# A change to a kernel

A Trainium2 kernel in raw Bass. Each change is traced through the code before it is run; then its result is given, and at the end why.

## The inputs

From the reference program:

~~~python
D_MODEL = 1024
BATCH = 1
SEQ = 512
DEPTH = 1
CHUNK = 64
SB_BLOCK = 128
SB_HEADS = 8
SB_HEAD_DIM = 64
SB_WIDTH = SB_HEADS * SB_HEAD_DIM
RET_HEADS = 8
RET_QK_DIM = 64
RET_V_DIM = 128
RET_QK_WIDTH = RET_HEADS * RET_QK_DIM
RET_V_WIDTH = RET_HEADS * RET_V_DIM
IN_COLS = 3 * SB_WIDTH + 2 * RET_QK_WIDTH + 2 * RET_V_WIDTH
N_BRANCHES = 2
ROPE_BASE = 10000.0
N_GROUPS = 4
EXPERTS_PER_GROUP = 4
N_EXPERTS = N_GROUPS * EXPERTS_PER_GROUP
TOP_K_IN_GROUP = 2
D_FF_EXPERT = 512
EPS = 1e-6
HEAD_DIM = 64
MIX_WIDTH = D_MODEL
N_HEADS_A = (MIX_WIDTH // 2) // HEAD_DIM
N_HEADS_B = (MIX_WIDTH // 2) // HEAD_DIM
D_NOPE = HEAD_DIM
D_ROPE = HEAD_DIM // 2
KV_RANK = 2 * HEAD_DIM
V_DIM = HEAD_DIM
IDX_HEADS = 8
IDX_DIM = HEAD_DIM
TOPK_MAX = 256
Q_BLOCK = 128
DILATED_PATTERNS = ((128, 1), (512, 4), (2048, 16))
CROSS_HEADS = 4
CROSS_HEAD_DIM = D_MODEL // CROSS_HEADS
MEM_TOKENS = 256
D_FF = 4 * D_MODEL
ROPE_THETA = 10000.0
NORM_EPS = 1e-6
_drawn_inputs = setup_inputs
def setup_inputs(seed=0):
    out = dict(first_inputs(seed))
    for name, value in second_inputs(seed + 1).items():
        if name != "x":
            out[name + "_2"] = value
    return out
def setup_inputs(seed=0):
    import zlib
    import numpy as np
    out = dict(_drawn_inputs(seed))
    spreads = {}
    factors = {'b_gate': 3.686,
     'ret_norm_g': 3.066,
     'b_group_router': 3.861,
     'b_expert_router': 4.508,
     'norm_mix_g_2': 3.004,
     'kv_norm_g_2': 8.0,
     'norm_cross_g_2': 8.0,
     'norm_mem_g_2': 8.0,
     'norm_mlp_g_2': 9.664,
     'norm_final_g_2': 7.425}
    for name, (base, spread) in spreads.items():
        noise = np.random.default_rng([zlib.crc32(name.encode()), seed]).standard_normal(out[name].shape)
        drawn = base * np.exp(spread * noise) if base else spread * noise
        out[name] = __import__('jax').numpy.asarray(drawn.astype(out[name].dtype))
    for name, factor in factors.items():
        out[name] = (out[name] * factor).astype(out[name].dtype)
    return out
~~~

## The kernel

This version passes the check below. Parts that the changes do not touch are left out, as marked.

~~~python
import numpy as np
import concourse.bass as bass
from concourse import mybir
F32 = mybir.dt.float32
FR = mybir.dt.float32r
I32 = mybir.dt.int32
U32 = mybir.dt.uint32
ACT = mybir.ActivationFunctionType
ALU = mybir.AluOpType
AX = mybir.AxisListType
P = 128
D = 1024
S = 512
KT = D // P
TB = S // P
HEADS = 8
HD = 64
RV = 128
NG, NE = 4, 16
NR = NG + NE
FF = 512
MEM = 256
CH_HEADS, CH_DIM = 4, 256
TOPK = min(256, S // 4)
# ... lines 25 to 29 left out
RING = 2
MOE_RING = 12
PAIRS = NE // 2
SEG = {512: 0, 384: 512, 128: 896, 256: 1024}
SPAN = 1280
COLS = {}
# ... lines 36 to 38 left out
    COLS[_name] = _at
    _at += _n
N_COLS = _at
# ... lines 42 to 49 left out
FIRST_CHUNK, FIRST_TILE = {}, {}
_c = _t = 0
for _name, _n in LAYERS:
    FIRST_CHUNK[_name], FIRST_TILE[_name] = _c, _t
# ... lines 54 to 58 left out
def build(nc, d, stop=None):
    BASE = 16512
    def at(name, kb, shape, dt=F32):
        return nc.alloc_sbuf_tensor_at(name, shape, dt, offset=BASE + int(kb * 1024))
# ... lines 63 to 69 left out
    x_hi = at("x_hi", 48, [P, KT, S], FR)
    x_lo = at("x_lo", 64, [P, KT, S], FR)
    y_hi = at("y_hi", 80, [P, KT, S], FR)
    y_lo = at("y_lo", 96, [P, KT, S], FR)
# ... lines 74 to 77 left out
    ones = at("ones", 129.5, [P, P])
    before = at("before", 130, [P, P])
# ... lines 80 to 83 left out
    cols = at("cols", 138.5, [P, N_COLS])
    def col(name, i=0):
        return cols[:, COLS[name] + i:COLS[name] + i + 1]
    psum = nc.alloc_psum_tensor("psum", [P, 8, 512], F32)
# ... lines 88 to 91 left out
    tile_done = sem("tile_done")
    bank_free = sem("bank_free")
    consts_landed = sem("consts_landed")
    def load_chunk(sp, c, i=0):
# ... lines 96 to 100 left out
    def split_hi(act, c, tiles_before, i=0, ti=0):
        if c >= N_CHUNKS:
            return
        if c >= RING:
            act.wait_ge(tile_done, tiles_before + ti)
        act.wait_ge(raw_landed[c % RING], 16 * (c // RING + 1) + 16 * i)
        act.activation(w_hi[c % RING][:, :], raw[c % RING][:, :], ACT.Copy).then_inc(hi_ready, 1)
# ... lines 108 to 124 left out
    def dense_sync(sp, name):
        n, k = turns(name)
        c0 = FIRST_CHUNK[name]
        loop(sp, n, lambda i: [load_chunk(sp, c0 + 4 + b, i) for b in range(k)])
    def dense_pool(pool, name, after=None):
        n, k = turns(name)
        c0 = FIRST_CHUNK[name]
        def body(i):
            for b in range(k):
                if after:
                    after(pool, i, b)
                split_lo(pool, c0 + 2 + b, i)
        loop(pool, n, body)
    def dense_act(act, name, evac=None, between=None):
        n, k = turns(name)
        c0, t0, per = FIRST_CHUNK[name], FIRST_TILE[name], per_chunk(name)
# ... lines 141 to 156 left out
    def dense_vector(dve, name, evac):
        n, k = turns(name)
        t0, per = FIRST_TILE[name], per_chunk(name)
        assert n == 1 or (k * per) % 4 == 0
        dve.wait_ge(bank_free, t0 + 4)
        def body(i):
            for j in range(k * per):
                evac(dve, i, j, (t0 + j) % 4)
        loop(dve, n, body)
# ... lines 166 to 169 left out
    def dense_pe(pe, name, ah, al, n_tok=S, kts=KT, token_major=False, between=None,
                 norm=None):
        n, k = turns(name)
        c0, t0, per = FIRST_CHUNK[name], FIRST_TILE[name], per_chunk(name)
        def body(i):
            for b in range(k):
# ... lines 176 to 178 left out
                pe.wait_ge(lo_ready, c0 + b + 1 + k * i)
                for m in range(per):
                    j = per * b + m
                    bank = (t0 + j) % 4
                    pe.wait_ge(bank_free, t0 + j + 1 + k * per * i)
                    for kt in range(kts):
                        if norm and j == 0:
                            norm.wait_split(pe, kt + 1)
# ... lines 187 to 190 left out
                        else:
                            mm = three_pass(pe, psum[:, bank, 0:n_tok], wh[:, m, kt, :], wl[:, m, kt, :],
                                            ah[:, kt, 0:n_tok], al[:, kt, 0:n_tok], kt == 0, kt == kts - 1)
                    mm.then_inc(tile_done, 1)
        if between:
            body(0)
            between()
# ... lines 198 to 203 stand in the diff
    class Norm:
        def __init__(self, tag, x, gain, temps_kb, n_tok=S, hi=None, lo=None, out=None, bank=0,
                     rstd_kb=None, y_kb=None, sums=True):
            self.x, self.gain, self.n, self.hi, self.lo, self.out, self.bank = x, gain, n_tok, hi, lo, out, bank
# ... lines 208 to 226 left out
        def act(self, act, arrived):
            self.act_sum(act, arrived)
            self.act_split(act)
        def vector(self, dve, arrived):
# ... lines 231 to 236 stand in the diff
                if kt >= 2:
                    act.wait_ge(n_added, add0 + kt - 1)
                act.activation(self.sq[kt % 2][:, :], self.x[:, kt, :], ACT.Square).then_inc(n_squared, 1)
            if meanwhile:
                meanwhile()
            if root:
                self.act_root(act)
        def act_root(self, act):
            act.wait_ge(n_summed, self.u + 1)
            act.activation(self.rms[:, :], psum[:, self.bank, 0:self.n], ACT.Sqrt, scale=1.0 / D, bias=col("eps"))\
               .then_inc(n_rooted, 1)
        def act_split(self, act):
            if self.hi is not None:
                for kt in range(KT):
# ... lines 251 to 268 stand in the diff
        def vector_split(self, dve, ready=None):
            if ready:
# ... lines 271 to 273 left out
            def low(kt):
                dve.wait_ge(n_high, self.s + kt + 1)
                dve.tensor_tensor(self.lo[:, kt, :], self.y[kt % 3][:, :], self.hi[:, kt, :].bitcast(F32),
                                  ALU.subtract).then_inc(n_low, 1)
# ... lines 278 to 287 left out
        def pe(self, pe):
            pe.wait_ge(n_added, (KT - 1) * (self.u + 1))
            pe.matmul(psum[:, self.bank, 0:self.n], ones[:, :], self.sum[:, :], start=True, stop=True)\
              .then_inc(n_summed, 1)
    dve_step = sem("dve_step")
    steps = {"dve": 0}
    def link(dve, ins):
# ... lines 295 to 306 stand in the diff
    x_landed = [sem(f"x_landed{g}") for g in range(4)]
    norm1 = Norm("norm1", res, "mix", 170, hi=x_hi, lo=x_lo)
# ... lines 309 to 313 left out
    with nc.Block() as block:
        @block.sync
        def _(sp):
            sp.dma_start(cols[:, :], d["cols"]).then_inc(cols_landed, 16)
# ... lines 318 to 328 left out
        def _(pool):
            pool.memset(ones[:, :], 1.0).then_inc(fills, 1)
            pool.memset(neg_ones[:, :], -1.0).then_inc(fills, 1)
            for c in range(RING):
                split_lo(pool, c)
            for name in ("sb_q", "sb_k", "sb_v"):
                dense_pool(pool, name)
        @block.vector
        def _(dve):
            dve.wait_ge(cols_landed, 16)
            norm1.vector(dve, lambda e, kt: [e.wait_ge(x_landed[g], 16) for g in range(4)])
# ... lines 340 to 354 left out
        def _(pe):
            pe.wait_ge(fills, 2)
            norm1.pe(pe)
            dense_pe(pe, "sb_q", x_hi, x_lo, norm=norm1)
            dense_pe(pe, "sb_k", x_hi, x_lo)
            dense_pe(pe, "sb_v", x_hi, x_lo, token_major=True)
    za = [at(f"sb_log{b}", 168 + 5 * b, [P, SPAN]) for b in range(2)]
    zw = [at(f"sb_weight{b}", 178 + 5 * b, [P, SPAN]) for b in range(2)]
    Z = [flat[:, 1536 * b:1536 * b + SPAN] for b in range(2)]
# ... lines 364 to 366 left out
    def span(j):
        n = S - P * j
        return SEG[n], n
    with nc.Block() as block:
# ... lines 371 to 427 left out
        def _(act):
            def log1p(h):
# ... lines 430 to 432 left out
                act.activation(za[h % 2][:, :], Z[h % 2], ACT.Abs).then_inc(log1p_steps, 1)
                act.wait_ge(log1p_steps, 3 * h + 1)
                act.activation(za[h % 2][:, :], za[h % 2][:, :], ACT.Exp, scale=-1.0).then_inc(log1p_steps, 1)
                act.wait_ge(log1p_steps, 3 * h + 2)
                act.activation(za[h % 2][:, :], za[h % 2][:, :], ACT.Ln, bias=1.0).then_inc(log1p_steps, 1)
            def weights(h):
                act.wait_ge(c_done, h + 1)
                if h >= 2:
                    act.wait_ge(y_done, h - 1)
                act.activation(zw[h % 2][:, :], Z[h % 2], ACT.Exp).then_inc(w_done, 1)
# ... lines 443 to 448 stand in the diff
                    log1p(h + 1)
                weights(h)
                if h >= 3 and h % 2 == 1:
                    high(h // 2 - 1)
            high(3)
        @block.gpsimd
        def _(pool):
            def mask(buf, done):
                for j in range(TB):
                    o, _ = span(j)
                    ins = pool.affine_select(out=buf[:, o:o + P], in_=buf[:, o:o + P], compare_op=ALU.is_gt, fill=0.0,
                                             base=0, pattern=[[1, P]], channel_multiplier=-1)
                ins.then_inc(done, 1)
# ... lines 462 to 468 left out
    gate = at("gate", 144, [P, KT, S])
    mix = at("mix", 190, [P, KT, S])
    ret_q = at("ret_q", 144, [P, 4, S])
    ret_k = at("ret_k", 152, [P, 4, S])
    ret_v = at("ret_v", 160, [P, TB, D])
    class Rotary:
# ... lines 475 to 478 left out
        def vector(self, dve, name, pairs):
            dve.wait_ge(bank_free, FIRST_TILE[name] + 4)
            for q in range(pairs):
# ... lines 482 to 486 left out
                dve.wait_ge(tile_done, t0 + 2)
                if u >= 2:
                    dve.wait_ge(self.rotated, 2 * (u - 1))
# ... lines 490 to 493 left out
        def pool(self, pool, name, out, q):
            u = self.pairs["pool"]
            self.pairs["pool"] += 1
            t = self.t[u % 2]
            pool.wait_ge(bank_free, FIRST_TILE[name] + 2 * q + 2 + 4)
# ... lines 499 to 543 stand in the diff
    rq = [[at(f"ret_{n}{b}", 96 + 2 * k + 8 * b, [P, S]) for b in range(2)] for k, n in enumerate(("sq", "rms", "rstd"))]
    r_landed = [sem(f"decay_landed{b}") for b in range(2)]
# ... lines 546 to 631 stand in the diff
    g_mul, g_hi, g_lo, m_add, m_hi, m_lo = (
        sem("mix_" + n) for n in ("gated", "gated_high", "gated_low", "sum", "high", "low"))
    mem = at("mem", 176, [P, KT, MEM])
    mem_landed = sem("mem_landed")
    m_high = at("mem_hi", 48, [P, KT, MEM], FR)
    m_low = at("mem_lo", 56, [P, KT, MEM], FR)
# ... lines 638 to 728 stand in the diff
        return dump(nc, d, sem, [(hn, 0, 8)])
# ... lines 730 to 952 left out
        def _(sp):
            sp.wait_ge(credits, 1)
            def body(n, i, r):
                for s in range(MOE_RING):
                    sp.wait_ge(moe_used, MOE_RING * n + s + 1)
                    sp.dma_start(ring[s][:, :], d["w_moe"][bass.ds(i, 1), s].rearrange("a p n -> p (a n)"))\
                      .then_inc(moe_landed[s], 16)
            expert_loop(sp, body)
# ... lines 961 to 1092 left out
        def _(sp):
            for q in range(TB):
                for k in range(2):
                    sp.dma_start(yrow[k][q][:, :], expert_rows[k * S + q * P:k * S + (q + 1) * P, :])\
                      .then_inc(yrows_landed[q], 16)
# ... lines 1098 to 1127 left out
        def _(pool):
            for q in range(TB):
                pool.wait_ge(yt_added, 2 * q + 2)
                if q >= 2:
                    pool.wait_ge(esq_done, 2 * (q - 1))
                pool.tensor_tensor(hg[q % 2][:, :, :], res[:, :, q * P:(q + 1) * P],
                                   wide(cols[:, COLS["end1"]:COLS["end1"] + KT], [P, KT, P], 2), ALU.mult)\
                    .then_inc(hg_done, 1)
# ... lines 1136 to 1179 left out
    bias = at("kept_bias", 178, [P, SPAN])
# ... lines 1181 to 1196 left out
    with nc.Block() as block:
        names = ("q_idx", "k_idx", "ckv_wi", "q_nope", "q_rope", "k_rope", "q_b", "k_b", "v_b")
        @block.sync
        def _(sp):
            sp.dma_start(w_uk[:, :, :], d["w_uk"]).then_inc(uk_landed, 16)
            o = SEG[P]
            sp.dma_start(bias[:, o:o + P], d["causal"][:, o:o + P]).then_inc(causal_landed, 16)
            for name in names:
                dense_sync(sp, name)
# ... lines 1206 to 1265 left out
        def _(dve):
# ... lines 1267 to 1292 left out
            def rope32(name, pairs):
                dve.wait_ge(bank_free, FIRST_TILE[name] + 4)
                for q in range(pairs):
# ... lines 1296 to 1298 left out
                    dve.wait_ge(tile_done, t0 + 2)
                    if u >= 2:
                        dve.wait_ge(rot2.rotated, 2 * (u - 1))
# ... lines 1302 to 1305 left out
            rounds8 = [qt for qt in range(1, TB) for _ in range(TOPK // 8)]
            turns8 = [lambda: rope32("q_rope", 2), lambda: rope32("k_rope", 1), lambda: rot2.vector(dve, "q_b", 2),
                      lambda: rot2.vector(dve, "k_b", 2)]
# ... lines 1309 to 1315 stand in the diff
                turn()
            for qt in rounds8[done:]:
                keep_eight(qt)
            dve.tensor_scalar(bias[:, 0:SEG[P]], bias[:, 0:SEG[P]], -2e38, -BIG, ALU.is_gt, ALU.mult)
            o = SEG[2 * P]
            dve.tensor_scalar(bias[:, o:o + 2 * P], bias[:, o:o + 2 * P], -2e38, -BIG, ALU.is_gt, ALU.mult)
        @block.tensor
        def _(pe):
            dense_pe(pe, "q_idx", x_hi, x_lo, norm=norm3)
            dense_pe(pe, "k_idx", x_hi, x_lo)
            c0, t0 = FIRST_CHUNK["ckv_wi"], FIRST_TILE["ckv_wi"]
            wh = w_hi[c0 % RING][:, :].rearrange("p (m k n) -> p m k n", k=KT, n=P)
            wl = w_lo[c0 % RING][:, :].rearrange("p (m k n) -> p m k n", k=KT, n=P)
            pe.wait_ge(lo_ready, c0 + 1)
# ... lines 1330 to 1334 left out
            for q in range(TB):
                for kt in range(KT):
                    tok = slice(q * P, (q + 1) * P)
                    out = psum[:, (t0 + 1) % 4, q * HEADS:(q + 1) * HEADS]
                    pe.matmul(out, x_hi[:, kt, tok], wh[:, 1, kt, 0:HEADS], start=(q == 0 and kt == 0), stop=False,
                              skip_group_check=True)
                    pe.matmul(out, x_hi[:, kt, tok], wl[:, 1, kt, 0:HEADS], start=False, stop=False,
                              skip_group_check=True)
                    mm = pe.matmul(out, x_lo[:, kt, tok], wh[:, 1, kt, 0:HEADS], start=False, stop=(kt == KT - 1),
                                   skip_group_check=True)
# ... lines 1345 to 1392 left out
        def _(sp):
            sp.dma_start(w_uv[:, :, :], d["w_uv"]).then_inc(a_in, 16)
            sp.dma_start(dil_bias[:, :], d["dil_bias"]).then_inc(a_in, 16)
# ... lines 1396 to 1499 left out
            def high(p):
                act.wait_ge(av_done, 2 * p + 2)
                act.activation(y_hi[:, p, :], psum[:, 7, :], ACT.Copy).then_inc(av_high, 1)
# ... lines 1503 to 1537 left out
    norm_cross = Norm("norm_cross", res, "cross", 160, hi=x_hi, lo=x_lo, bank=4)
    norm_mlp = Norm("norm_mlp", res, "mlp", 160, hi=x_hi, lo=x_lo, bank=4)
# ... lines 1540 to 1546 left out
    cs_done, cs_max, cs_exp, cs_norm, ct_done2, ct_read2, cv_done, cv_high, cv_low = (
        sem("cross_" + n) for n in ("scores", "max", "exp", "normed", "probs_t", "probs_t_read", "values",
                                    "values_high", "values_low"))
    with nc.Block() as block:
        names = ("out2", "q_cross", "o_cross")
        @block.sync
        def _(sp):
            sp.dma_start(kc[:, :, :], kc_rows).then_inc(kv_moved, 16)
            sp.dma_start(vc[:, :, :], vc_rows).then_inc(kv_moved, 16)
            for name in names:
                dense_sync(sp, name)
        @block.gpsimd
        def _(pool):
            for name in names:
                dense_pool(pool, name)
        @block.scalar
        def _(act):
            dense_act(act, "out2")
            norm_cross.act(act, lambda e, kt: e.wait_ge(bank_free, FIRST_TILE["out2"] + kt + 5))
            dense_act(act, "q_cross", lambda e, i, j, bank: e.activation(
                qc[:, bass.ds(4 * i + j, 1), :], psum[:, bank:bank + 1, :], ACT.Copy).then_inc(bank_free, 1))
            def exp(h):
                act.wait_ge(cs_max, h + 1)
                for q in range(TB):
                    ins = act.activation(cs[h % 2][:, q, :], flat[:, 1024 * (h % 2) + 256 * q:1024 * (h % 2) + 256 * (q + 1)],
                                         ACT.Exp, bias=cnm[h % 2][:, q:q + 1], scale=CH_DIM ** -0.5,
                                         accum_out=csm[h % 2][:, q:q + 1])
                ins.then_inc(cs_exp, 1)
# ... lines 1575 to 1580 left out
            def high(t):
                act.wait_ge(cv_done, t + 1)
                act.activation(y_hi[:, t, :], psum[:, 6 + t % 2, :], ACT.Copy).then_inc(cv_high, 1)
            exp(0)
            for h in range(CH_HEADS):
                if h + 1 < CH_HEADS:
                    exp(h + 1)
                copy_t(h)
                high(2 * h)
                high(2 * h + 1)
            dense_act(act, "o_cross")
# ... lines 1592 to 1600 stand in the diff
                link(dve, dve.tensor_reduce(cmx[b][:, :], flat[:, 1024 * b:1024 * b + 1024]
# ... lines 1602 to 1614 left out
            for h in range(CH_HEADS):
# ... lines 1616 to 1618 left out
                if h >= 1:
                    low(2 * h - 2)
# ... lines 1621 to 1629 stand in the diff
            norm_cross.pe(pe)
            dense_pe(pe, "q_cross", x_hi, x_lo, norm=norm_cross)
            pe.wait_ge(bank_free, FIRST_TILE["o_cross"] + 4)
            pe.wait_ge(kv_moved, 64)
            def scores(h):
# ... lines 1635 to 1651 left out
            def values(h):
# ... lines 1653 to 1677 left out
    norm_end2 = Norm("norm_end2", res, "final", 184, out=res, bank=4)
    f_squared, f_high, f_low, stored = sem("mlp_squared"), sem("mlp_high"), sem("mlp_low"), sem("stored")
    ORDER = [n for n, _ in LAYERS[-2 * G:]]
    LAST = ORDER[-1]
    with nc.Block() as block:
        @block.sync
        def _(sp):
            for name in ORDER:
                dense_sync(sp, name)
            for k in range(4):
                norm_end2.wait_scaled(sp, 2 * (k + 1))
                sp.dma_start(d["out"][:, 2 * k:2 * k + 2, :], res[:, 2 * k:2 * k + 2, :]).then_inc(stored, 16)
            sp.wait_ge(stored, 64)
        @block.gpsimd
        def _(pool):
            for name in ORDER[:-1]:
                dense_pool(pool, name)
            for b in range(RING):
                split_lo(pool, FIRST_CHUNK[LAST] + 2 + b)
        @block.scalar
        def _(act):
            norm_mlp.act_split(act)
            for name in ORDER:
                t0, c0, g = FIRST_TILE[name], FIRST_CHUNK[name], int(name[-1])
                if name[:2] == "up":
                    act.wait_ge(bank_free, t0 + 4)
                    for t in range(KT):
                        act.wait_ge(tile_done, t0 + t + 1)
# ... lines 1706 to 1709 left out
                        act.activation(f_hi[g % 2][:, t, :], f_relu[t % 4][:, :], ACT.Square).then_inc(f_high, 1)
                        if t % 2 == 1:
                            split_hi(act, c0 + 2 + t // 2, t0 + t + 1)
                elif name != LAST:
                    dense_act(act, name)
                else:
                    for b in range(RING):
                        split_hi(act, c0 + 2 + b, t0 + 2 * (b + 1))
            norm_end2.act(act, lambda e, kt: e.wait_ge(bank_free, FIRST_TILE[LAST] + kt + 5))
        @block.vector
        def _(dve):
            def low(g, t):
                dve.wait_ge(f_high, KT * g + t + 1)
                dve.wait_ge(f_squared, KT * g + t + 1)
                dve.tensor_tensor(f_lo[g % 2][:, t, :], f_sq[t % 2][:, :], f_hi[g % 2][:, t, :].bitcast(F32),
                                  ALU.subtract).then_inc(f_low, 1)
            norm_mlp.vector_split(dve)
            for name in ORDER:
                t0, g = FIRST_TILE[name], int(name[-1])
                if name[:2] == "up":
                    for t in range(KT):
# ... lines 1731 to 1735 left out
                        if t >= 1:
# ... lines 1737 to 1745 stand in the diff
                g = int(name[-1])
                if name[:2] == "up":
                    dense_pe(pe, name, x_hi, x_lo, norm=norm_mlp if g == 0 else None)
# ... lines 1749 to 1752 left out
def dump(nc, d, sem, what):
    s = sem("dumped")
    with nc.Block() as block:
        @block.sync
        def _(sp):
            for i, (t, o, n) in enumerate(what):
                ap = t[:, 0:n, :]
                sp.dma_start(d["out"][:, o:o + n, :], ap if t.dtype == F32 else ap.bitcast(F32)).then_inc(s, 16)
            sp.wait_ge(s, 16 * len(what))
def _chunks(w, kts=KT):
# ... lines 1763 to 1826 left out
    decay = np.exp(log_gamma[:, None, None] * dist) * seen * HD ** -0.5
# ... lines 1828 to 1870 left out
~~~

## The check

Each version is built for the chip and then run in the instruction-level simulator with its race detector on. The run must end, and the outputs must be finite and agree with the reference within bounds. A version can fail by a data race, a semaphore race, a deadlock, NaN or inf, wrong values, a read of memory that it has not written, or a refusal by the build. The simulator fills memory that was never written with NaN and refuses most reads of bytes that still belong to an earlier tile. The race detector takes semaphore waits and drains, with what follows from them, as order. Queue order serves between TensorE's matmuls and transposes, except in the row-tile case below; on another engine it does not order a compute instruction's write after an earlier compute instruction's read, whatever the distance. It also counts as data races, when nothing orders them, two engines on one PSUM bank and 32-partition quadrant, reads included; two matmuls from different row tiles of one tiling mode into one bank and quadrant; and two Pool instructions in which different Q7 cores both read or both write the same 16 partitions, the cores being counted from each operand's start partition. A wait on an engine's compute instruction covers its earlier compute instructions. Most reads of SBUF or PSUM bytes last written under another tensor's name are refused, padding included.

## Change 1, to the kernel above

~~~diff
--- before.py
+++ after.py
@@ -198,6 +198,7 @@
             body(1)
         else:
             loop(pe, n, body)
+    warm = at("warm", 207.5, [P, 1])
     n_squared, n_added, n_summed, n_rooted, n_inverted, n_scaled, n_high, n_low = (
         sem("norm_" + x) for x in ("squared", "added", "summed", "rooted", "inverted", "scaled", "high", "low"))
     norms = {"sums": 0, "all": 0, "split": 0}
@@ -231,6 +232,8 @@
             self.vector_sum(dve, arrived)
             self.vector_split(dve)
         def act_sum(self, act, arrived, meanwhile=None, root=True):
+            if root:
+                act.activation(warm[:, :], col("eps"), ACT.Sqrt)
             sq0, add0 = KT * self.u, (KT - 1) * self.u
             for kt in range(KT):
                 arrived(act, kt)
@@ -251,18 +254,19 @@
                     act.wait_ge(n_scaled, KT * self.a + kt + 1)
                     act.activation(self.hi[:, kt, :], self.y[kt % 3][:, :], ACT.Copy).then_inc(n_high, 1)
         def vector_sum(self, dve, arrived, invert=True):
-            sq0, add0 = KT * self.u, (KT - 1) * self.u
             arrived(dve, KT - 1)
             for kt in range(1, KT):
-                dve.wait_ge(n_squared, sq0 + kt + 1)
-                if kt == 1:
-                    dve.tensor_tensor(self.sum[:, :], self.sq[0][:, :], self.sq[1][:, :], ALU.add).then_inc(n_added, 1)
-                else:
-                    dve.wait_ge(n_added, add0 + kt - 1)
-                    dve.tensor_tensor(self.sum[:, :], self.sum[:, :], self.sq[kt % 2][:, :], ALU.add)\
-                       .then_inc(n_added, 1)
+                self.add_square(dve, kt)
             if invert:
                 self.vector_invert(dve)
+        def add_square(self, dve, kt):
+            dve.wait_ge(n_squared, KT * self.u + kt + 1)
+            if kt == 1:
+                a, b = self.sq
+            else:
+                a, b = self.sum, self.sq[kt % 2]
+                dve.wait_ge(n_added, (KT - 1) * self.u + kt - 1)
+            dve.tensor_tensor(self.sum[:, :], a[:, :], b[:, :], ALU.add).then_inc(n_added, 1)
         def vector_invert(self, dve):
             dve.wait_ge(n_rooted, self.u + 1)
             dve.reciprocal(self.rstd[:, :], self.rms[:, :]).then_inc(n_inverted, 1)
@@ -295,12 +299,17 @@
         steps["dve"] += 1
         ins.then_inc(dve_step, 1)
         dve.wait_ge(dve_step, steps["dve"])
-    def add_residual(dve, name):
+    def add_residual(dve, name, norm=None):
         t0 = FIRST_TILE[name]
         dve.wait_ge(bank_free, t0 + 4)
         for t in range(KT):
             dve.wait_ge(tile_done, t0 + t + 1)
             dve.tensor_tensor(res[:, t, :], res[:, t, :], psum[:, (t0 + t) % 4, :], ALU.add).then_inc(bank_free, 1)
+            if norm and t >= 2:
+                norm.add_square(dve, t - 1)
+        if norm:
+            norm.add_square(dve, KT - 1)
+            norm.vector_invert(dve)
     sb_q = at("sb_q", 144, [P, 4, S])
     sb_k = at("sb_k", 152, [P, 4, S])
     sb_v = at("sb_v", 160, [P, TB, S])
@@ -443,6 +452,7 @@
             def high(p):
                 act.wait_ge(y_done, 2 * p + 2)
                 act.activation(y_hi[:, p, :], psum[:, 6 + p % 2, :], ACT.Copy).then_inc(y_high, 1)
+            act.preload_act_table_set("natural_log_exp_and_others")
             log1p(0)
             for h in range(HEADS):
                 if h + 1 < HEADS:
@@ -499,45 +509,37 @@
             pool.tensor_tensor(out[:, 2 * q, :], t[0][:, :], t[1][:, :], ALU.subtract).then_inc(self.rotated, 1)
             pool.tensor_tensor(out[:, 2 * q + 1, :], t[2][:, :], t[3][:, :], ALU.add).then_inc(self.rotated, 1)
     rot1 = Rotary("rot1", (88, 104))
-    with nc.Block() as block:
-        names = ("gate_sb", "sb_out", "ret_q", "ret_k", "ret_v")
-        @block.sync
-        def _(sp):
-            for name in names:
-                dense_sync(sp, name)
-        @block.gpsimd
-        def _(pool):
-            for name in names:
-                rope_to = {"ret_q": ret_q, "ret_k": ret_k}.get(name)
-                dense_pool(pool, name, after=rope_to and (lambda e, i, b: rot1.pool(e, name, rope_to, b)))
-        @block.scalar
-        def _(act):
-            dense_act(act, "gate_sb", lambda e, i, j, bank: e.activation(
-                gate[:, bass.ds(4 * i + j, 1), :], psum[:, bank:bank + 1, :], ACT.Sigmoid,
-                bias=cols[:, bass.ds(4 * i + j + COLS["bgate"], 1)]).then_inc(bank_free, 1))
-            for name in ("sb_out", "ret_q", "ret_k"):
-                dense_act(act, name)
-            dense_act(act, "ret_v", lambda e, i, j, bank: e.activation(
-                ret_v[:, j % 4, bass.ds(512 * i + 256 * (j // 4), 256)], psum[:, bank, 0:256], ACT.Copy)
-                .then_inc(bank_free, 1))
-        @block.vector
-        def _(dve):
-            def gated(e, i, j, bank):
-                e.wait_ge(tile_done, FIRST_TILE["sb_out"] + j + 1)
-                e.tensor_tensor(mix[:, j, :], psum[:, bank, :], gate[:, j, :], ALU.mult).then_inc(bank_free, 1)
-            dve.wait_ge(bank_free, FIRST_TILE["sb_out"] + 4)
-            dense_vector(dve, "sb_out", gated)
-            rot1.vector(dve, "ret_q", 2)
-            rot1.vector(dve, "ret_k", 2)
-        @block.tensor
-        def _(pe):
-            dense_pe(pe, "gate_sb", x_hi, x_lo)
-            dense_pe(pe, "sb_out", y_hi, y_lo, kts=4)
-            dense_pe(pe, "ret_q", x_hi, x_lo)
-            dense_pe(pe, "ret_k", x_hi, x_lo)
-            dense_pe(pe, "ret_v", x_hi, x_lo, token_major=True)
-    if stop == "retqk":
-        return dump(nc, d, sem, [(ret_q, 0, 4), (ret_k, 4, 4)])
+    names3 = ("gate_sb", "sb_out", "ret_q", "ret_k", "ret_v")
+    def gate_sync(sp):
+        for name in names3:
+            dense_sync(sp, name)
+    def gate_gpsimd(pool):
+        for name in names3:
+            rope_to = {"ret_q": ret_q, "ret_k": ret_k}.get(name)
+            dense_pool(pool, name, after=rope_to and (lambda e, i, b: rot1.pool(e, name, rope_to, b)))
+    def gate_scalar(act):
+        dense_act(act, "gate_sb", lambda e, i, j, bank: e.activation(
+            gate[:, bass.ds(4 * i + j, 1), :], psum[:, bank:bank + 1, :], ACT.Sigmoid,
+            bias=cols[:, bass.ds(4 * i + j + COLS["bgate"], 1)]).then_inc(bank_free, 1))
+        for name in ("sb_out", "ret_q", "ret_k"):
+            dense_act(act, name)
+        dense_act(act, "ret_v", lambda e, i, j, bank: e.activation(
+            ret_v[:, j % 4, bass.ds(512 * i + 256 * (j // 4), 256)], psum[:, bank, 0:256], ACT.Copy)
+            .then_inc(bank_free, 1))
+    def gate_vector(dve):
+        def gated(e, i, j, bank):
+            e.wait_ge(tile_done, FIRST_TILE["sb_out"] + j + 1)
+            e.tensor_tensor(mix[:, j, :], psum[:, bank, :], gate[:, j, :], ALU.mult).then_inc(bank_free, 1)
+        dve.wait_ge(bank_free, FIRST_TILE["sb_out"] + 4)
+        dense_vector(dve, "sb_out", gated)
+        rot1.vector(dve, "ret_q", 2)
+        rot1.vector(dve, "ret_k", 2)
+    def gate_tensor(pe):
+        dense_pe(pe, "gate_sb", x_hi, x_lo)
+        dense_pe(pe, "sb_out", y_hi, y_lo, kts=4)
+        dense_pe(pe, "ret_q", x_hi, x_lo)
+        dense_pe(pe, "ret_k", x_hi, x_lo)
+        dense_pe(pe, "ret_v", x_hi, x_lo, token_major=True)
     prod = [at(f"ret_prod{b}", 176 + 5 * b, [P, SPAN]) for b in range(2)]
     dec = [at(f"decay{b}", 186 + 2 * b, [P, S]) for b in range(2)]
     ret_y = at("ret_y", 80, [P, KT, S])
@@ -546,86 +548,85 @@
     rs_done, rp_done, rv_done, rc_done, rsq_done, rm_done, rr_done, ri_done, ry_done = (
         sem("ret_" + n) for n in ("scores", "decayed", "values", "copied", "squared", "summed", "rooted", "inverted",
                                   "normed"))
-    with nc.Block() as block:
-        @block.sync
-        def _(sp):
-            for h in range(HEADS):
+    def retention_first_decays(sp):
+        for h in range(2):
+            sp.dma_start(dec[h][:, :], d["decay"][h]).then_inc(r_landed[h], 16)
+    def retention_sync(sp):
+        for h in range(2, HEADS):
+            sp.wait_ge(rp_done, h - 1)
+            sp.dma_start(dec[h % 2][:, :], d["decay"][h]).then_inc(r_landed[h % 2], 16)
+    def retention_tensor(pe):
+        pe.wait_ge(rot1.rotated, 2 * 4)
+        pe.wait_ge(bank_free, FIRST_TILE["ret_g"] + 4)
+        def scores(h):
+            r, g = 32 * (h % 4), 2 * (h // 4)
+            if h >= 2:
+                pe.wait_ge(rp_done, h - 1)
+            for j in range(TB):
+                o, n = span(j)
+                for half in range(2):
+                    mm = pe.matmul(Z[h % 2][:, o:o + n], ret_k[r:r + 32, g + half, j * P:(j + 1) * P],
+                                   ret_q[r:r + 32, g + half, j * P:S], start=(half == 0 and j != 3), stop=True,
+                                   skip_group_check=True)
+            mm.then_inc(rs_done, 1)
+        def values(h):
+            pe.wait_ge(rp_done, h + 1)
+            if h >= 2:
+                pe.wait_ge(rr_done, h - 1)
+            for j in range(TB):
+                o, n = span(j)
+                mm = pe.matmul(psum[:, 6 + h % 2, S - n:S], ret_v[:, j, h * RV:(h + 1) * RV],
+                               prod[h % 2][:, o:o + n], start=(j == 0), stop=(j == TB - 1), skip_group_check=True)
+            mm.then_inc(rv_done, 1)
+        def mean_square(h):
+            pe.wait_ge(rsq_done, h + 1)
+            pe.matmul(psum[:, 6 + h % 2, :], ones[:, :], rq[0][h % 2][:, :], start=True, stop=True)\
+              .then_inc(rm_done, 1)
+        scores(0)
+        for h in range(HEADS):
+            if h + 1 < HEADS:
+                scores(h + 1)
+            values(h)
+            if h >= 1:
+                mean_square(h - 1)
+        mean_square(HEADS - 1)
+    def retention_vector(dve):
+        def decayed(h):
+            dve.wait_ge(rs_done, h + 1)
+            dve.wait_ge(r_landed[h % 2], 16 * (h // 2 + 1))
+            if h >= 2:
+                dve.wait_ge(rv_done, h - 1)
+            for j in range(TB):
+                o, n = span(j)
+                ins = dve.tensor_tensor(prod[h % 2][:, o:o + n], Z[h % 2][:, o:o + n], dec[h % 2][:, 0:n], ALU.mult)
+            ins.then_inc(rp_done, 1)
+        def norm(h):
+            dve.wait_ge(rr_done, h + 1)
+            dve.reciprocal(rq[2][h % 2][:, :], rq[1][h % 2][:, :]).then_inc(ri_done, 1)
+            dve.wait_ge(ri_done, h + 1)
+            dve.scalar_tensor_tensor(out=ret_y[:, h, :], in0=ret_y[:, h, :], scalar=col("ret", h),
+                                     in1=rq[2][h % 2][:, :], op0=ALU.mult, op1=ALU.mult).then_inc(ry_done, 1)
+        for h in range(HEADS):
+            decayed(h)
+            if h >= 2:
+                norm(h - 2)
+        norm(HEADS - 2)
+        norm(HEADS - 1)
+    def retention_scalar(act):
+        for h in range(HEADS + 1):
+            if h < HEADS:
+                act.wait_ge(rv_done, h + 1)
+                act.activation(ret_y[:, h, :], psum[:, 6 + h % 2, :], ACT.Copy).then_inc(rc_done, 1)
                 if h >= 2:
-                    sp.wait_ge(rp_done, h - 1)
-                sp.dma_start(dec[h % 2][:, :], d["decay"][h]).then_inc(r_landed[h % 2], 16)
-        @block.tensor
-        def _(pe):
-            def scores(h):
-                r, g = 32 * (h % 4), 2 * (h // 4)
-                if h >= 2:
-                    pe.wait_ge(rp_done, h - 1)
-                for j in range(TB):
-                    o, n = span(j)
-                    for half in range(2):
-                        mm = pe.matmul(Z[h % 2][:, o:o + n], ret_k[r:r + 32, g + half, j * P:(j + 1) * P],
-                                       ret_q[r:r + 32, g + half, j * P:S], start=(half == 0 and j != 3), stop=True,
-                                       skip_group_check=True)
-                mm.then_inc(rs_done, 1)
-            def values(h):
-                pe.wait_ge(rp_done, h + 1)
-                if h >= 2:
-                    pe.wait_ge(rr_done, h - 1)
-                for j in range(TB):
-                    o, n = span(j)
-                    mm = pe.matmul(psum[:, 6 + h % 2, S - n:S], ret_v[:, j, h * RV:(h + 1) * RV],
-                                   prod[h % 2][:, o:o + n], start=(j == 0), stop=(j == TB - 1), skip_group_check=True)
-                mm.then_inc(rv_done, 1)
-            def mean_square(h):
-                pe.wait_ge(rsq_done, h + 1)
-                pe.matmul(psum[:, 6 + h % 2, :], ones[:, :], rq[0][h % 2][:, :], start=True, stop=True)\
-                  .then_inc(rm_done, 1)
-            scores(0)
-            for h in range(HEADS):
-                if h + 1 < HEADS:
-                    scores(h + 1)
-                values(h)
-                if h >= 1:
-                    mean_square(h - 1)
-            mean_square(HEADS - 1)
-        @block.vector
-        def _(dve):
-            def decayed(h):
-                dve.wait_ge(rs_done, h + 1)
-                dve.wait_ge(r_landed[h % 2], 16 * (h // 2 + 1))
-                if h >= 2:
-                    dve.wait_ge(rv_done, h - 1)
-                for j in range(TB):
-                    o, n = span(j)
-                    ins = dve.tensor_tensor(prod[h % 2][:, o:o + n], Z[h % 2][:, o:o + n], dec[h % 2][:, 0:n], ALU.mult)
-                ins.then_inc(rp_done, 1)
-            def norm(h):
-                dve.wait_ge(rr_done, h + 1)
-                dve.reciprocal(rq[2][h % 2][:, :], rq[1][h % 2][:, :]).then_inc(ri_done, 1)
-                dve.wait_ge(ri_done, h + 1)
-                dve.scalar_tensor_tensor(out=ret_y[:, h, :], in0=ret_y[:, h, :], scalar=col("ret", h),
-                                         in1=rq[2][h % 2][:, :], op0=ALU.mult, op1=ALU.mult).then_inc(ry_done, 1)
-            for h in range(HEADS):
-                decayed(h)
-                if h >= 2:
-                    norm(h - 2)
-            norm(HEADS - 2)
-            norm(HEADS - 1)
-        @block.scalar
-        def _(act):
-            for h in range(HEADS + 1):
-                if h < HEADS:
-                    act.wait_ge(rv_done, h + 1)
-                    act.activation(ret_y[:, h, :], psum[:, 6 + h % 2, :], ACT.Copy).then_inc(rc_done, 1)
-                    if h >= 2:
-                        act.wait_ge(rm_done, h - 1)
-                    act.activation(rq[0][h % 2][:, :], psum[:, 6 + h % 2, :], ACT.Square).then_inc(rsq_done, 1)
-                if h >= 1:
-                    g = h - 1
-                    act.wait_ge(rm_done, g + 1)
-                    if g >= 2:
-                        act.wait_ge(ri_done, g - 1)
-                    act.activation(rq[1][g % 2][:, :], psum[:, 6 + g % 2, :], ACT.Sqrt, scale=1.0 / RV, bias=col("eps"))\
-                       .then_inc(rr_done, 1)
+                    act.wait_ge(rm_done, h - 1)
+                act.activation(rq[0][h % 2][:, :], psum[:, 6 + h % 2, :], ACT.Square).then_inc(rsq_done, 1)
+            if h >= 1:
+                g = h - 1
+                act.wait_ge(rm_done, g + 1)
+                if g >= 2:
+                    act.wait_ge(ri_done, g - 1)
+                act.activation(rq[1][g % 2][:, :], psum[:, 6 + g % 2, :], ACT.Sqrt, scale=1.0 / RV, bias=col("eps"))\
+                   .then_inc(rr_done, 1)
     g_tmp = [at(f"g_tmp{b}", 144 + 2 * b, [P, S]) for b in range(4)]
     gate2 = at("gate2", 160, [P, KT, S])
     m_tmp = [at(f"m_tmp{b}", 152 + 2 * b, [P, S]) for b in range(4)]
@@ -638,91 +639,112 @@
     norm_mem = Norm("norm_mem", mem, "mem", 184, n_tok=MEM, hi=m_high, lo=m_low, bank=7, rstd_kb=140, y_kb=141)
     norm2 = Norm("norm2", res, "ffn", 184, out=at("hn", 144, [P, KT, S]))
     hn = norm2.out
+    names5 = ("ret_g", "gate_ret", "ret_out", "out")
+    def mix_sync(sp):
+        sp.wait_ge(rv_done, HEADS)
+        sp.dma_start(mem[:, :, :], d["mem"]).then_inc(mem_landed, 16)
+        for name in names5:
+            dense_sync(sp, name)
+    def mix_gpsimd(pool):
+        for name in names5:
+            dense_pool(pool, name)
+    def mix_scalar(act):
+        t0, c0 = FIRST_TILE["ret_g"], FIRST_CHUNK["ret_g"]
+        norm_mem.act_sum(act, lambda e, kt: e.wait_ge(mem_landed, 16), root=False)
+        def high(t):
+            act.wait_ge(g_mul, t + 1)
+            act.activation(y_hi[:, t, :], g_tmp[t % 4][:, :], ACT.Copy).then_inc(g_hi, 1)
+        act.wait_ge(bank_free, t0 + 4)
+        for t in range(KT):
+            act.wait_ge(tile_done, t0 + t + 1)
+            if t >= 4:
+                act.wait_ge(g_lo, t - 3)
+            act.activation(g_tmp[t % 4][:, :], psum[:, (t0 + t) % 4, :], ACT.Silu).then_inc(bank_free, 1)
+            if t % 2 == 1:
+                split_hi(act, c0 + 2 + t // 2, t0 + t + 1)
+            if t >= 1:
+                high(t - 1)
+        high(KT - 1)
+        dense_act(act, "gate_ret", lambda e, i, j, bank: e.activation(
+            gate2[:, bass.ds(4 * i + j, 1), :], psum[:, bank:bank + 1, :], ACT.Sigmoid,
+            bias=cols[:, bass.ds(4 * i + j + COLS["bgate"] + KT, 1)]).then_inc(bank_free, 1))
+        norm_mem.act_root(act)
+        t0, c0 = FIRST_TILE["ret_out"], FIRST_CHUNK["ret_out"]
+        for t in range(KT):
+            act.wait_ge(m_add, t + 1)
+            act.activation(x_hi[:, t, :], mix[:, t, :], ACT.Copy).then_inc(m_hi, 1)
+            if t % 2 == 1:
+                split_hi(act, c0 + 2 + t // 2, t0 + t + 1)
+        dense_act(act, "out")
+        norm2.act_sum(act, lambda e, kt: e.wait_ge(bank_free, FIRST_TILE["out"] + kt + 5))
+    def mix_vector(dve):
+        dve.wait_ge(ry_done, HEADS)
+        t0 = FIRST_TILE["ret_g"]
+        norm_mem.vector_sum(dve, lambda e, kt: None, invert=False)
+        def gated_low(t):
+            dve.wait_ge(g_hi, t + 1)
+            dve.tensor_tensor(y_lo[:, t, :], g_tmp[t % 4][:, :], y_hi[:, t, :].bitcast(F32), ALU.subtract)\
+               .then_inc(g_lo, 1)
+        for t in range(KT):
+            dve.wait_ge(bank_free, t0 + t + 5)
+            dve.tensor_tensor(g_tmp[t % 4][:, :], g_tmp[t % 4][:, :], ret_y[:, t, :], ALU.mult).then_inc(g_mul, 1)
+            if t >= 1:
+                gated_low(t - 1)
+        gated_low(KT - 1)
+        norm_mem.vector_invert(dve)
+        t0 = FIRST_TILE["ret_out"]
+        dve.wait_ge(bank_free, t0 + 4)
+        def mix_low(t):
+            dve.wait_ge(m_hi, t + 1)
+            dve.tensor_tensor(x_lo[:, t, :], mix[:, t, :], x_hi[:, t, :].bitcast(F32), ALU.subtract).then_inc(m_lo, 1)
+        for t in range(KT):
+            dve.wait_ge(tile_done, t0 + t + 1)
+            if t >= 4:
+                dve.wait_ge(m_add, t - 3)
+            dve.tensor_tensor(m_tmp[t % 4][:, :], psum[:, (t0 + t) % 4, :], gate2[:, t, :], ALU.mult)\
+               .then_inc(bank_free, 1)
+            dve.wait_ge(bank_free, t0 + t + 5)
+            dve.tensor_tensor(mix[:, t, :], mix[:, t, :], m_tmp[t % 4][:, :], ALU.add).then_inc(m_add, 1)
+            if t >= 1:
+                mix_low(t - 1)
+        mix_low(KT - 1)
+        add_residual(dve, "out", norm2)
+    def mix_tensor(pe):
+        dense_pe(pe, "ret_g", x_hi, x_lo)
+        pe.wait_ge(rr_done, HEADS)
+        norm_mem.pe(pe)
+        dense_pe(pe, "gate_ret", x_hi, x_lo)
+        pe.wait_ge(g_lo, KT)
+        dense_pe(pe, "ret_out", y_hi, y_lo)
+        pe.wait_ge(m_lo, KT)
+        dense_pe(pe, "out", x_hi, x_lo)
+        norm2.pe(pe)
     with nc.Block() as block:
-        names = ("ret_g", "gate_ret", "ret_out", "out")
         @block.sync
         def _(sp):
-            sp.dma_start(mem[:, :, :], d["mem"]).then_inc(mem_landed, 16)
-            for name in names:
-                dense_sync(sp, name)
+            retention_first_decays(sp)
+            gate_sync(sp)
+            retention_sync(sp)
+            mix_sync(sp)
         @block.gpsimd
         def _(pool):
-            for name in names:
-                dense_pool(pool, name)
+            gate_gpsimd(pool)
+            mix_gpsimd(pool)
         @block.scalar
         def _(act):
-            t0, c0 = FIRST_TILE["ret_g"], FIRST_CHUNK["ret_g"]
-            norm_mem.act_sum(act, lambda e, kt: e.wait_ge(mem_landed, 16), root=False)
-            def high(t):
-                act.wait_ge(g_mul, t + 1)
-                act.activation(y_hi[:, t, :], g_tmp[t % 4][:, :], ACT.Copy).then_inc(g_hi, 1)
-            act.wait_ge(bank_free, t0 + 4)
-            for t in range(KT):
-                act.wait_ge(tile_done, t0 + t + 1)
-                if t >= 4:
-                    act.wait_ge(g_lo, t - 3)
-                act.activation(g_tmp[t % 4][:, :], psum[:, (t0 + t) % 4, :], ACT.Silu).then_inc(bank_free, 1)
-                if t % 2 == 1:
-                    split_hi(act, c0 + 2 + t // 2, t0 + t + 1)
-                if t >= 1:
-                    high(t - 1)
-            high(KT - 1)
-            dense_act(act, "gate_ret", lambda e, i, j, bank: e.activation(
-                gate2[:, bass.ds(4 * i + j, 1), :], psum[:, bank:bank + 1, :], ACT.Sigmoid,
-                bias=cols[:, bass.ds(4 * i + j + COLS["bgate"] + KT, 1)]).then_inc(bank_free, 1))
-            norm_mem.act_root(act)
-            t0, c0 = FIRST_TILE["ret_out"], FIRST_CHUNK["ret_out"]
-            for t in range(KT):
-                act.wait_ge(m_add, t + 1)
-                act.activation(x_hi[:, t, :], mix[:, t, :], ACT.Copy).then_inc(m_hi, 1)
-                if t % 2 == 1:
-                    split_hi(act, c0 + 2 + t // 2, t0 + t + 1)
-            dense_act(act, "out")
-            norm2.act_sum(act, lambda e, kt: e.wait_ge(bank_free, FIRST_TILE["out"] + kt + 5))
+            gate_scalar(act)
+            retention_scalar(act)
+            mix_scalar(act)
         @block.vector
         def _(dve):
-            t0 = FIRST_TILE["ret_g"]
-            norm_mem.vector_sum(dve, lambda e, kt: None, invert=False)
-            def gated_low(t):
-                dve.wait_ge(g_hi, t + 1)
-                dve.tensor_tensor(y_lo[:, t, :], g_tmp[t % 4][:, :], y_hi[:, t, :].bitcast(F32), ALU.subtract)\
-                   .then_inc(g_lo, 1)
-            for t in range(KT):
-                dve.wait_ge(bank_free, t0 + t + 5)
-                dve.tensor_tensor(g_tmp[t % 4][:, :], g_tmp[t % 4][:, :], ret_y[:, t, :], ALU.mult).then_inc(g_mul, 1)
-                if t >= 1:
-                    gated_low(t - 1)
-            gated_low(KT - 1)
-            norm_mem.vector_invert(dve)
-            t0 = FIRST_TILE["ret_out"]
-            dve.wait_ge(bank_free, t0 + 4)
-            def mix_low(t):
-                dve.wait_ge(m_hi, t + 1)
-                dve.tensor_tensor(x_lo[:, t, :], mix[:, t, :], x_hi[:, t, :].bitcast(F32), ALU.subtract).then_inc(m_lo, 1)
-            for t in range(KT):
-                dve.wait_ge(tile_done, t0 + t + 1)
-                if t >= 4:
-                    dve.wait_ge(m_add, t - 3)
-                dve.tensor_tensor(m_tmp[t % 4][:, :], psum[:, (t0 + t) % 4, :], gate2[:, t, :], ALU.mult)\
-                   .then_inc(bank_free, 1)
-                dve.wait_ge(bank_free, t0 + t + 5)
-                dve.tensor_tensor(mix[:, t, :], mix[:, t, :], m_tmp[t % 4][:, :], ALU.add).then_inc(m_add, 1)
-                if t >= 1:
-                    mix_low(t - 1)
-            mix_low(KT - 1)
-            add_residual(dve, "out")
-            dve.wait_ge(bank_free, t0 + KT + 4)
-            norm2.vector_sum(dve, lambda e, kt: None)
+            gate_vector(dve)
+            retention_vector(dve)
+            mix_vector(dve)
         @block.tensor
         def _(pe):
-            dense_pe(pe, "ret_g", x_hi, x_lo)
-            norm_mem.pe(pe)
-            dense_pe(pe, "gate_ret", x_hi, x_lo)
-            pe.wait_ge(g_lo, KT)
-            dense_pe(pe, "ret_out", y_hi, y_lo)
-            pe.wait_ge(m_lo, KT)
-            dense_pe(pe, "out", x_hi, x_lo)
-            norm2.pe(pe)
+            gate_tensor(pe)
+            retention_tensor(pe)
+            mix_tensor(pe)
     if stop == "h":
         return dump(nc, d, sem, [(res, 0, 8)])
     if stop == "hn":
@@ -1309,7 +1331,7 @@
             dve.wait_ge(li_masked, TB - 1)
             done = 0
             for k, turn in enumerate(turns8):
-                upto = len(rounds8) * (k + 1) // 5
+                upto = len(rounds8) * (2, 4, 5, 6)[k] // 6
                 for qt in rounds8[done:upto]:
                     keep_eight(qt)
                 done = upto
@@ -1592,9 +1614,8 @@
             norm_mlp.act_sum(act, lambda e, kt: e.wait_ge(bank_free, FIRST_TILE["o_cross"] + kt + 5))
         @block.vector
         def _(dve):
-            add_residual(dve, "out2")
-            dve.wait_ge(bank_free, FIRST_TILE["out2"] + KT + 4)
-            norm_cross.vector(dve, lambda e, kt: None)
+            add_residual(dve, "out2", norm_cross)
+            norm_cross.vector_split(dve)
             def top(h):
                 b = h % 2
                 dve.wait_ge(cs_done, h + 1)
@@ -1621,9 +1642,7 @@
                     low(2 * h - 1)
             low(KT - 2)
             low(KT - 1)
-            add_residual(dve, "o_cross")
-            dve.wait_ge(bank_free, FIRST_TILE["o_cross"] + KT + 4)
-            norm_mlp.vector_sum(dve, lambda e, kt: None)
+            add_residual(dve, "o_cross", norm_mlp)
         @block.tensor
         def _(pe):
             dense_pe(pe, "out2", y_hi, y_lo)
@@ -1737,9 +1756,8 @@
                             low(g, t - 1)
                     low(g, KT - 1)
                 else:
-                    add_residual(dve, name)
-            dve.wait_ge(bank_free, FIRST_TILE[LAST] + KT + 4)
-            norm_end2.vector(dve, lambda e, kt: None)
+                    add_residual(dve, name, norm_end2 if name == LAST else None)
+            norm_end2.vector_split(dve)
         @block.tensor
         def _(pe):
             for name in ORDER:
~~~

### Trace

1. Hunks in order.
- `warm` [P,1] at 207.5 KB.
- `act_sum` gains a Sqrt into `warm` from `col("eps")` when `root`.
- `vector_sum` is refactored around `add_square(dve, kt)`.
- `add_residual` takes `norm` and puts `add_square` between the residual tiles, then `vector_invert`.
- `preload_act_table_set` is added before `log1p(0)`.
- The gate, retention and mix blocks become functions in one Block. New waits are `rot1.rotated` 8, `bank_free`, `rv_done` 8, `ry_done` 8 and `rr_done` 8. The first two decays load early, and the `retqk` dump is gone.
- The `rounds8` shares become 2, 4, 5, 6 sixths.
- out2, o_cross and LAST use the new `add_residual`.

2. `warm`: 16512 + 207.5·1024 = 228992, plus 4 is 228996, under 224 KiB = 229376. It is never read. The added instruction reads `col("eps")` before any other wait in `act_sum`. Formerly ACT's first read of it, in `act_root`, followed `n_summed`, which goes back to the vector engine's `cols_landed` wait. Does ACT wait for `cols_landed` in the norm1 block? Those lines (340 to 354) are left out, so this stays open.

3. `add_square` against the old loop: kt=1 unpacks the two `sq` buffers and adds them. For kt≥2 it waits on `n_added` (KT-1)·u+kt-1 and adds `sq[kt % 2]`. Arithmetic and counts are identical.

4. Merged block, gate to retention. Scores read ret_q and ret_k: two names times two pairs, each with two increments, give 8, matching `2 * 4`. ret_v's evacuations end with `bank_free` at FIRST_TILE["ret_g"]+4, which the next wait demands, so banks 0 to 3 are drained before Z is written. ret_y (80 to 96 KB) covers y_hi and Rotary scratch. ACT writes it after `rv_done`, which follows PE's sb_out reads and the `rotated` wait. dec occupies 186 to 190 KB; gate, ret_v and mix occupy 144 to 176 and 190 to 206 KB, so the early DMA touches none of them.

5. Retention to mix. mem (176 to 184 KB) lies on prod; SP waits on `rv_done` 8, so every matmul that reads prod is done. norm_mem's squares from 184 KB follow `mem_landed`, and dec's last read precedes `rp_done` 8, which values(7) awaited. ret_g reuses banks 0 to 3 after `rp_done` 8, so the last Z reads are over. Bank 7 for `norm_mem.pe` follows `rr_done` 8. y_lo covers rq, and the vector engine first waits on `ry_done` 8. g_tmp over ret_q follows ret_g's `tile_done`, later on PE than scores. y_hi[t] over ret_y[t] waits on `g_mul` t+1. The merge is ordered by these waits.

6. `add_residual(dve, "out", norm2)`. Can the vector engine now block on ACT while ACT waits for tiles that need the vector engine? Let t0 be out's first tile, with `bank_free` at t0+4 on entry. PE's tile j waits on `bank_free` t0+j+1.
- t=0: res tile 0 added, `bank_free` t0+5.
- t=1: t0+6.
- t=2: t0+7, then `add_square(dve, 1)` waits on `n_squared` 8u+2.
Those squares come from `norm2.act_sum`, which on ACT follows `dense_act(act, "out")`.

7. When does `dense_act(act, "out")` end? Its body is left out, but the rest pins it down. out is 1024 wide: eight tiles, two per chunk, four chunks, as in ret_out's hand-written `split_hi(act, c0 + 2 + t // 2, t0 + t + 1)`. `dense_pool` for out calls `split_lo(pool, c0 + 2 + b, i)` up to c0+5 in this same block, and later layers use those chunks. ACT's only splitter in this stretch is `dense_act`, placed before `act_sum`. `split_hi` on c0+5 overwrites `w_hi[c % RING]`, with RING 2 the slot of c0+3, which tiles 6 and 7 read. Its `act.wait_ge(tile_done, tiles_before + ti)` therefore has to reach t0+8.

8. Tile 7 on PE waits on `bank_free` t0+8. The vector engine is stopped after three evacuations, at t0+7; the fourth comes at t=3, behind the blocked `add_square(1)`. So PE finishes tile 6, with `tile_done` t0+7, and stops. ACT waits for t0+8 and starts no square. The vector engine waits for ACT's second square. This is a closed cycle of three engines.

9. Could an initial value or another engine break it? `bank_free` starts 4 ahead, as `bank_free, FIRST_TILE["out"] + kt + 5` for tile kt confirms, and only the vector engine drains out. The old form had no cycle, because `add_residual` drained all eight tiles before its first `n_squared` wait. Timing does not matter: every dependency is by count.

10. Other uses. out2 and o_cross have the same form, `dense_act` and then the norm's `act_sum`. LAST is different: ACT splits only `for b in range(RING)`, waiting for at most t0+4, and tile 3 needs only `bank_free` t0+4. There the squares start and the chain moves: square 2 waits for `add_square(1)`, issued at t=2.

11. `rounds8`: 3·(TOPK//8) = 48 rounds, with cuts at 16, 32, 40 and 48. The closing loop `rounds8[done:]` is then empty, so all rounds still run once and in order. For `preload_act_table_set`, the Trainium skill describes ACT_TABLE_LOAD and the set named, which holds exp and ln; the builder's method is not shown.

12. Weighing: the count cycle at layer "out" is met on every schedule. The open `cols_landed` question comes earlier in the program but rests on unseen lines. The merge itself appears sound. The forecast is that the run stops with the vector engine, ACT and PE waiting on one another.

Verdict before the run: it deadlocks (chance of passing: 6 in 100).

### Result

The version deadlocked.

~~~text
DeadlockException: Deadlock detected!
simulate(): machine quiescent with 43 timeline(s) still parked — deadlock:
  core 0 I-11228: parked on SemWait { wait: SyncWait { sync_type: semaphore, id: 103, ant_name: Some("lo_ready"), wait_mode: sem_ge_reg, wait_value: None, wait_reg: Some("SP_tmp_1360") }, receive_overhead_ns: 0 }
  core 0 I-1502: parked on SemWait { wait: SyncWait { sync_type: semaphore, id: 102, ant_name: Some("hi_ready"), wait_mode: sem_ge_reg, wait_value: None, wait_reg: Some("Pool_tmp_1499") }, receive_overhead_ns: 35 }
  core 0 I-1993: parked on SemWait { wait: SyncWait { sync_type: semaphore, id: 104, ant_name: Some("tile_done"), wait_mode: sem_ge_reg, wait_value: None, wait_reg: Some("Activation_tmp_1990") }, receive_overhead_ns: 4 }
  core 0 I-2268: parked on SemWait { wait: SyncWait { sync_type: semaphore, id: 107, ant_name: Some("norm_squared"), wait_mode: sem_ge_imm, wait_value: Some(18), wait_reg: None }, receive_overhead_ns: 7 }
  core 0 I-3582: parked on SemWait { wait: SyncWait { sync_type: semaphore, id: 105, ant_name: Some("bank_free"), wait_mode: sem_ge_reg, wait_value: None, wait_reg: Some("PE_tmp_3579") }, receive_overhead_ns: 29 }
[cut]
~~~

## Trying a fix

Steps 6 to 8 found this: `norm_squared` 18 is 8·2+2, `add_square(1)` of `norm2` after three evacuations. A repair must evacuate tile 3 before any square wait, in the shared `add_residual`. Step 2's `eps` read gets a `cols_landed` wait too, as a precaution.

~~~diff
--- before.py
+++ after.py
@@ -234,4 +234,5 @@
         def act_sum(self, act, arrived, meanwhile=None, root=True):
             if root:
+                act.wait_ge(cols_landed, 16)
                 act.activation(warm[:, :], col("eps"), ACT.Sqrt)
             sq0, add0 = KT * self.u, (KT - 1) * self.u
@@ -306,7 +307,8 @@
             dve.wait_ge(tile_done, t0 + t + 1)
             dve.tensor_tensor(res[:, t, :], res[:, t, :], psum[:, (t0 + t) % 4, :], ALU.add).then_inc(bank_free, 1)
-            if norm and t >= 2:
-                norm.add_square(dve, t - 1)
+            if norm and t >= 3:
+                norm.add_square(dve, t - 2)
         if norm:
+            norm.add_square(dve, KT - 2)
             norm.add_square(dve, KT - 1)
             norm.vector_invert(dve)
~~~

The first square wait now follows `bank_free` t0+8, so PE can run tile 7, ACT reaches `act_sum`, and squares 0 and 1 need only tiles already evacuated. Adds 1 to 5 run in the loop and 6 and 7 after it, seven in all. The `cols_landed` count persists, so its wait cannot block later norms. The main risk is a race in the merged block or in left-out lines that the deadlock hid. Chance of passing: 80 in 100.

The patched version passed the check.

The pass confirms that PE, ACT and the vector engine no longer wait in a cycle; the patched version was not run on a chip. "A repair must evacuate tile 3 before any square wait" is too strong: ACT could issue early squares between its splits. The patch cures the fault, giving up one tile of interleaving, at `LAST` too. The `cols_landed` wait guessed at left-out lines.

## Why change 1 failed

The rule comes from the code's counts: a wait placed inside a tile-draining loop is safe only if the engine it waits for can get there with the banks freed so far. Before the change, `add_residual` drained all eight tiles before `norm2.vector_sum` waited for a square. A chip would hang too: the Trainium skill lists unsatisfiable semaphore waits as a usual cause of hangs.

The trace in hindsight. Steps 6 to 9 decided it and hold. Step 7 inferred the end of `dense_act`, whose body is left out, from the code around it; ACT's parked `tile_done` wait agrees with it. Step 10's reading of out2 and o_cross was not run in the failing version; the patched version changes both, and `LAST`, through the shared `add_residual`. Step 2's doubt about `cols_landed` is settled by the failing run: it made the `warm` read in the norm1 block without the added wait and went on to `norm2` with no race reported, so the read was ordered without it.

To carry over. When a consumer's tile-draining loop gains a wait on another engine's result, check whether that engine first waits for later tiles of the same loop; compare the free-bank count at the new wait with the last tile the other engine needs.
